# Normalised input, pooled mixing, three-branch gated attention, merge and output projection

A Trainium2 kernel in Tile, and a series of changes to it. Each change is traced through the code, then its result is given.

plan() lists 314 weight units in the order in which the host packs them, and the main loop takes one unit per step s. Each step loads raw weights up to AHEAD units ahead, cuts them into a high and a low float32r tile up to CUT units ahead (both up to five units further in the last steps), and then runs the unit's matmuls on TensorE into PSUM. Most of the remaining work (evacuation, rotary embedding, transposes, attention, merging) sits in generators in the lanes e, a, c, d and b; advance() gives the head of each lane one next per step, after the unit's matmuls. Most SBUF tiles share 46 slots of tag B and 8 of tag H, and PSUM tiles share the tags P, S and T. Semaphores follow from the tracked reads and writes of each tile in code order, so a read is ordered only behind writes that stand before it in that order.

## The inputs

The reference program's inputs, by name, type and shape:

~~~text
x: float32 [1, 256, 2048]
norm_w: float32 [1, 2048]
w_in: float32 [1, 2048, 9264]
pool_mix: float32 [1, 4, 256, 256]
pool_scale: float32 [1, 1024]
cmp_pe_k: float32 [1, 32, 128]
cmp_w1_k: float32 [1, 32, 128, 256]
cmp_w2_k: float32 [1, 256, 128]
cmp_pe_v: float32 [1, 32, 128]
cmp_w1_v: float32 [1, 32, 128, 256]
cmp_w2_v: float32 [1, 256, 128]
w_pool_out: float32 [1, 1024, 2048]
w_nsa_out: float32 [1, 2048, 2048]
w_merge: float32 [1, 2048, 4096]
b_merge: float32 [1, 4096]
w_out: float32 [1, 2048, 2048]
final_norm_w: float32 [2048]
~~~

## The kernel

This version passes the check below.

~~~python
import math
from collections import deque
import numpy as np
import concourse.bass as bass
import concourse.bacc as bacc
import concourse.tile as tile
from concourse import mybir
from concourse.bass_utils import run_bass_kernel_spmd
F32 = mybir.dt.float32
F32R = mybir.dt.float32r
BF16 = mybir.dt.bfloat16
AF = mybir.ActivationFunctionType
OP = mybir.AluOpType
AX = mybir.AxisListType
PSUM = bass.MemoryType.PSUM
D = 2048
S = 256
KT = D // 128
PW = 1024
NQ, NKV, GRP, HD = 16, 4, 4, 128
KVW = NKV * HD
CB, CS, CH = 32, 16, 256
NCMP = (S - CB) // CS + 1
WINDOWS = (2, 4, 8, 16)
EPS = 1e-6
NEG = -1e30
SCALE = HD ** -0.5
NBR = 3 * NQ
U0 = 0
GP0 = U0 + PW
Q0 = GP0 + PW
KC0 = Q0 + D
VC0 = KC0 + KVW
KS0 = VC0 + KVW
VS0 = KS0 + KVW
KW0 = VS0 + KVW
VW0 = KW0 + KVW
GN0 = VW0 + KVW
GB0 = GN0 + D
PCOLS = list(range(U0, U0 + PW)) + list(range(GP0, GP0 + PW)) + list(range(GB0, GB0 + NBR))
PCH = [(0, 420), (420, 840), (840, 1260), (1260, 1680), (1680, 2096)]
CONST = {}
_off = 0
for _n, _w in (("ident", 128), ("m0", 272), ("m1", 272), ("cos", 128), ("sin", 256), ("inval", 1),
               ("pair", 2), ("ccos", 64), ("csin", 128), ("psc", 8), ("pek", 32), ("pev", 32),
               ("w2k", 256), ("w2v", 256)):
    CONST[_n] = (_off, _off + _w)
    _off += _w
NCONST = _off + (_off % 2)
NB = 1056
def tables():
    half = HD // 2
    inv = (10000.0 ** (-np.arange(half, dtype=np.float64) / half)).astype(np.float32)
    def rot(pos):
        ang = (pos.astype(np.float32)[:, None] * inv[None, :]).astype(np.float64)
        return np.cos(ang).astype(np.float32), np.sin(ang).astype(np.float32)
    t = {}
    t["ident"] = np.eye(128, dtype=np.float32)
    q = np.arange(128)
    causal = np.where(q[None, :] <= q[:, None], 0.0, NEG).astype(np.float32)
    n = np.arange(16)
    end = n * CS + CB - 1
    cm = [np.where((end[None, :] <= (i * 128 + q)[:, None]) & (n < NCMP)[None, :], 0.0, NEG).astype(np.float32)
          for i in range(2)]
    t["m0"] = np.concatenate([cm[0], causal, causal], 1)
    t["m1"] = np.concatenate([cm[1], np.zeros((128, 256), np.float32)], 1)
    c, s = rot(np.arange(S))
    t["cos"] = np.concatenate([c[:128], c[128:]], 1)
    t["sin"] = np.concatenate([-s[:128], s[:128], -s[128:], s[128:]], 1)
    t["inval"] = (q < CB - 1).astype(np.float32)[:, None]
    rows = np.arange(128)
    g = (rows % 32) // 16
    t["pair"] = np.stack([g == 0, g == 1], 1).astype(np.float32)
    c, s = rot(np.arange(NCMP) * CS + CB - 1)
    c, s = np.repeat(c, NKV, 0), np.repeat(s, NKV, 0)
    pad = np.zeros((128 - NCMP * NKV, half), np.float32)
    t["ccos"] = np.concatenate([c, pad], 0)
    t["csin"] = np.concatenate([np.concatenate([-s, s], 1), np.concatenate([pad, pad], 1)], 0)
    tt = np.arange(S)
    band = np.zeros((128, 4, 384), np.float32)
    icnt = np.zeros((4, S), np.float32)
    for gi, w in enumerate(WINDOWS):
        cnt = np.minimum(tt + 1, w).astype(np.float32)
        m = ((tt[:, None] <= tt[None, :]) & (tt[:, None] > tt[None, :] - w)).astype(np.float32)
        m -= np.diag(cnt)
        band[:, gi, :256] = m[:128]
        band[:, gi, 256:] = m[128:, 128:]
        icnt[gi] = 1.0 / cnt
    t["band"] = band.reshape(128, 1536)
    t["icnt"] = np.ascontiguousarray(np.broadcast_to(icnt.reshape(1, 1024), (128, 1024)))
    return t
class Unit:
    def __init__(self, n, mm=None, pre=None, post=None):
        self.n, self.mm, self.pre, self.post = n, mm, pre, post
        self.off = 0
def units_of(kind, i):
    if kind == "mix":
        return 2
    return 4 if kind == "po" else 8
def chunk(kind, i=0):
    return [(kind, i, j) for j in range(units_of(kind, i))]
def plan():
    seq = []
    for two in zip(chunk("p", 0), chunk("p", 1)):
        seq += two
    for c in (("p", 2), ("mix", 0), ("p", 3), ("p", 4), ("kc", 0), ("vc", 0)):
        seq += chunk(*c)
    for w, pair in (("w1k", ("ks", "kw")), ("w1v", ("vs", "vw"))):
        big = chunk(pair[0]) + chunk(pair[1])
        for j, u in enumerate(chunk(w)):
            seq += big[2 * j:2 * j + 2] + [u]
    for i in range(4):
        for kind in ("gn", "q", "m", "po"):
            seq += chunk(kind, i)
    for c in (("m", 4), ("m", 5), ("no", 0), ("no", 1), ("m", 6), ("no", 2), ("m", 7), ("no", 3)):
        seq += chunk(*c)
    for i in range(4):
        seq += chunk("wo", i)
    return seq
KVCOL = {"kc": KC0, "vc": VC0, "ks": KS0, "kw": KW0, "vs": VS0, "vw": VW0}
def columns(kind, i):
    if kind == "p":
        return PCOLS[PCH[i][0]:PCH[i][1]]
    if kind in KVCOL:
        return slice(KVCOL[kind], KVCOL[kind] + KVW)
    if kind == "q":
        return slice(Q0 + i * 512, Q0 + i * 512 + 512)
    if kind == "gn":
        return slice(GN0 + i * 512, GN0 + i * 512 + 512)
    return slice(i * 512, i * 512 + 512)
def width(kind, i):
    return PCH[i][1] - PCH[i][0] if kind == "p" else 512
SOURCE = {"m": "w_merge", "po": "w_pool_out", "no": "w_nsa_out", "wo": "w_out"}
def pack_weights(a):
    packed = {}
    for kind, i, j in plan():
        if j:
            continue
        if kind == "mix":
            m = a["pool_mix"].reshape(4, 2, 128, 256).transpose(2, 0, 1, 3).reshape(128, 2, 1024)
            w = m.transpose(1, 0, 2)
        elif kind in ("w1k", "w1v"):
            w = a["cmp_w1_k" if kind == "w1k" else "cmp_w1_v"].reshape(2, 8, 2, 128, CH).transpose(1, 3, 2, 0, 4)
        else:
            w = a[SOURCE.get(kind, "w_in")]
            w = w.reshape(w.shape[-2], w.shape[-1])[:, columns(kind, i)]
            w = w.reshape(w.shape[0] // 256, 2, 128, -1).transpose(0, 2, 1, 3)
        packed[kind, i] = np.ascontiguousarray(w).reshape(w.shape[0], -1)
    return np.concatenate([packed[kind, i][j] for kind, i, j in plan()])
def body(nc, tc, d, out):
    wts, xT, xn, cst, bic, nwt, bmr, fnw = (d[k] for k in ("wts", "xT", "xn", "cst", "bic", "nwt", "bmr", "fnw"))
    sb = tc.alloc_tile_pool(name="sb", bufs=1)
    cp = tc.alloc_tile_pool(name="cp", bufs=1)
    pp = tc.alloc_tile_pool(name="pp", bufs=1, space=PSUM)
    def blk(dt, name):
        return sb.tile([128, NB], dt, tag="B", bufs=NBLK, name=name)
    def half(dt, name):
        return sb.tile([128, 512], dt, tag="H", bufs=NHALF, name=name)
    def small(cols, name, bufs=4):
        return sb.tile([128, cols], F32, tag=f"s{cols}", bufs=bufs, name=name)
    def psum(tag, name):
        return pp.tile([128, 512], F32, tag=tag, bufs={"P": 4, "S": 2, "T": 2}[tag], name=name)
    mm, act, dve, pool = nc.tensor.matmul, nc.scalar.activation, nc.vector, nc.gpsimd
    def split(hi, lo, src, scale=None, eng=None):
        if scale is None:
            act(hi, src, AF.Copy)
            (eng or dve).tensor_tensor(lo, src, hi.bitcast(F32), op=OP.subtract)
        else:
            act(hi, src, AF.Copy, scale=scale)
            dve.scalar_tensor_tensor(lo, src, scale, hi.bitcast(F32), op0=OP.mult, op1=OP.subtract)
    def split4(parts, srcs):
        for (hi, lo), x in zip(parts, srcs):
            act(hi, x, AF.Copy)
        for (hi, lo), x in zip(parts, srcs):
            dve.tensor_tensor(lo, x, hi.bitcast(F32), op=OP.subtract)
    def mm3(o, ah, al, bh, bl, start, stop):
        mm(o, ah, bh, start=start, stop=False)
        mm(o, ah, bl, start=False, stop=False)
        mm(o, al, bh, start=False, stop=stop)
    nw = cp.tile([128, KT], F32, name="nw")
    ct = cp.tile([128, NCONST], F32, name="ct")
    def C(name):
        a, b = CONST[name]
        return ct[:, a:b]
    rstd = cp.tile([128, 2], F32, name="rstd")
    cosr = cp.tile([128, 2, 64], F32, name="cosr")
    sinr = cp.tile([128, 2, 2, 64], F32, name="sinr")
    gates = cp.tile([128, NQ, 2, 3], F32, name="gates")
    ss2 = cp.tile([128, 2, 5], F32, name="ss2")
    lanes = {k: deque() for k in "eacdb"}
    def later(lane, gen):
        lanes[lane].append(gen)
    def advance():
        for qd in lanes.values():
            if qd:
                try:
                    next(qd[0])
                except StopIteration:
                    qd.popleft()
    def rsqrt(r, v):
        t = small(2, "rt")[:, :v.shape[1]]
        act(r, v, AF.Sqrt)
        dve.reciprocal(r, r)
        dve.tensor_tensor(t, r, r, op=OP.mult)
        dve.tensor_tensor(t, t, v, op=OP.mult)
        dve.tensor_scalar(t, t, -0.5, 1.5, op0=OP.mult, op1=OP.add)
        return t
    xh, xl = [], []
    def x_piece(j):
        st = half(F32, f"xs{j}")
        if j == 0:
            nc.scalar.dma_start(nw, nwt)
            nc.scalar.dma_start(st[:, :256], xT[j][:, :256])
            unit_load(0, 0)
            nc.sync.dma_start(st[:, 256:], xT[j][:, 256:])
            unit_load(0, 1)
        else:
            nc.sync.dma_start(st, xT[j])
        if j % 2 == 0:
            xh.append(blk(F32R, f"xh{j}"))
            xl.append(blk(F32R, f"xl{j}"))
        return st
    def x_split(j, st, k):
        kt = 2 * j + k
        o = (kt % 4) * 256
        split(xh[kt // 4][:, o:o + 256], xl[kt // 4][:, o:o + 256], st[:, k * 256:k * 256 + 256],
              scale=nw[:, kt:kt + 1])
    def xs(kt, tok):
        o = (kt % 4) * 256 + tok * 128
        return xh[kt // 4][:, o:o + 128], xl[kt // 4][:, o:o + 128]
    sq = cp.tile([128, 512], F32, name="sq")
    ones = cp.tile([128, 2], F32, name="ones")
    def x_square(j, st):
        if j == 0:
            pool.memset(ones, 1.0)
            act(sq, st, AF.Square)
        else:
            act(st, st, AF.Square)
            pool.tensor_tensor(sq, sq, st, op=OP.add)
    def warm():
        z = half(BF16, "zero")
        dve.memset(z, 0.0)
        ps = psum("T", "warm")
        for _ in range(NWARM):
            mm(ps, z[:, :128], z, start=True, stop=True)
    def norms():
        yield
        ps = psum("T", "nrm")
        for tok in range(2):
            for k in range(2):
                o = k * 256 + tok * 128
                mm(ps[:, tok * 2:tok * 2 + 2], sq[:, o:o + 128], ones, start=k == 0, stop=k == 1)
        v = small(2, "rv")
        dve.tensor_scalar(v, ps[:, :4].rearrange("p (t c) -> p t c", t=2)[:, :, 0], 1.0 / D, EPS,
                          op0=OP.mult, op1=OP.add)
        yield
        t = rsqrt(rstd, v)
        dve.tensor_tensor(rstd, rstd, t, op=OP.mult)
        yield
    def rope_tables():
        for tok in range(2):
            r = rstd[:, tok:tok + 1]
            dve.tensor_scalar(cosr[:, tok], C("cos")[:, tok * 64:tok * 64 + 64], r, None, op0=OP.mult)
            dve.tensor_scalar(sinr[:, tok].rearrange("p a b -> p (a b)"),
                              C("sin")[:, tok * 128:tok * 128 + 128], r, None, op0=OP.mult)
        yield
    uh = [None, None]
    ul = [None, None]
    gpn = [None, None]
    mixw = []
    gpT = []
    yph, ypl = [], []
    def evac_p(i, ps):
        c0, c1 = PCH[i]
        for tok in range(2):
            r = rstd[:, tok:tok + 1]
            a, b = c0, min(c1, PW)
            if a < b:
                if uh[tok] is None:
                    uh[tok], ul[tok] = blk(F32R, f"uh{tok}"), blk(F32R, f"ul{tok}")
                split(uh[tok][:, a:b], ul[tok][:, a:b], ps[tok][:, :b - a], scale=r)
                if b < c1:
                    yield
            a, b = max(c0, PW), min(c1, 2 * PW)
            if a < b:
                if gpn[tok] is None:
                    gpn[tok] = blk(F32, f"gpn{tok}")
                act(gpn[tok][:, a - PW:b - PW], ps[tok][:, a - c0:b - c0], AF.Silu, scale=r)
            a, b = 2 * PW, c1
            if a < b:
                act(gates[:, :, tok, :], ps[tok][:, a - c0:b - c0].rearrange("p (h b) -> p h b", b=3),
                    AF.Sigmoid, scale=r)
            if tok == 0:
                yield
        if i == 2:
            later("a", pool_sums())
        if i == 4:
            later("a", pool_mix())
    plh, pll = [], []
    bt = []
    def pool_load():
        bt.extend(blk(F32, f"bt{k}") for k in range(3))
        for k, w in enumerate((1024, 512, 1024)):
            nc.sync.dma_start(bt[k][:, :w], bic[k][:, :w])
    def pool_bands():
        r1 = blk(F32R, "r1")
        r2 = blk(F32R, "r2")
        act(r1[:, :1024], bt[0][:, :1024], AF.Copy)
        act(r2[:, :512], bt[1][:, :512], AF.Copy)
        bt[:2] = [r1, r2]
        yield
    def pool_sums():
        r1, r2, ic = bt
        bt.clear()
        yield
        t = None
        for j in range(9):
            if j:
                split(plh[-1][:, o], pll[-1][:, o], t, eng=pool)
            if j == 8:
                break
            g = j // 2
            ps = psum("T", f"pp{j}")[:, :256]
            c = slice(j * 128, j * 128 + 128)
            mm(ps, uh[0][:, c], r1[:, g * 256:g * 256 + 256], start=True, stop=False)
            mm(ps, ul[0][:, c], r1[:, g * 256:g * 256 + 256], start=False, stop=False)
            mm(ps[:, 128:], uh[1][:, c], r2[:, g * 128:g * 128 + 128], start=False, stop=False)
            mm(ps[:, 128:], ul[1][:, c], r2[:, g * 128:g * 128 + 128], start=False, stop=True)
            t = half(F32, f"pt{j}")[:, :256]
            dve.tensor_tensor(t, ps, ic[:, g * 256:g * 256 + 256], op=OP.mult)
            if j % 4 == 0:
                plh.append(blk(F32R, f"plh{j}"))
                pll.append(blk(F32R, f"pll{j}"))
            o = slice((j % 4) * 256, (j % 4) * 256 + 256)
            yield
    def pool_mix():
        yield
        for j in range(8):
            ps = psum("T", f"gt{j}")
            for tok in range(2):
                nc.tensor.transpose(ps[:, tok * 128:tok * 128 + 128], gpn[tok][:, j * 128:j * 128 + 128], C("ident"))
            if j % 4 == 0:
                gpT.append(blk(F32, f"gpT{j}"))
            act(gpT[-1][:, (j % 4) * 256:(j % 4) * 256 + 256], ps[:, :256], AF.Copy, scale=C("psc")[:, j:j + 1])
            if j % 2:
                yield
        t = None
        for j in range(9):
            if j:
                split(yph[-1][:, o], ypl[-1][:, o], t, eng=pool)
            if j == 8:
                break
            g, dt = divmod(j, 2)
            ps = psum("T", f"mz{j}")[:, :256]
            for c2 in range(2):
                k = g * 2 + c2
                wh, wl = mixw[k // 4]
                o = (k % 4) * 256 + dt * 128
                ah, al = wh[:, o:o + 128], wl[:, o:o + 128]
                o = (k % 4) * 256
                mm3(ps, ah, al, plh[k // 4][:, o:o + 256], pll[k // 4][:, o:o + 256], c2 == 0, c2 == 1)
            t = half(F32, f"yt{j}")[:, :256]
            o = slice((j % 4) * 256, (j % 4) * 256 + 256)
            dve.tensor_tensor(t, ps, gpT[j // 4][:, o], op=OP.mult)
            if j % 4 == 0:
                yph.append(blk(F32R, f"yph{j}"))
                ypl.append(blk(F32R, f"ypl{j}"))
            yield
    KTt = [blk(F32R, f"KT{h}") for h in range(NKV)]
    Vt = {}
    cst_ = {}
    vstk = cp.tile([96, NKV, 128], F32R, name="vstk")
    def kth(h, a, b):
        return KTt[h][:, a:b], KTt[h][:, 528 + a:528 + b]
    def rope(ps, tok, name):
        a, b = half(F32, name + "a"), half(F32, name + "b")
        v = ps.rearrange("p (h e c) -> p h e c", h=4, e=2)
        bv = b.rearrange("p (h e c) -> p h e c", h=4, e=2)
        cb = cosr[:, tok][:, None, :].to_broadcast([128, 8, 64])
        dve.tensor_tensor(a.rearrange("p (h c) -> p h c", c=64), ps.rearrange("p (h c) -> p h c", c=64), cb, op=OP.mult)
        for e in range(2):
            sbv = sinr[:, tok, e][:, None, :].to_broadcast([128, 4, 64])
            dve.tensor_tensor(bv[:, :, e], v[:, :, 1 - e], sbv, op=OP.mult)
        pool.tensor_tensor(a, a, b, op=OP.add)
        return a
    def evac_ck(kind, ps):
        nat = []
        for tok in range(2):
            t = half(F32, f"{kind}n{tok}")
            act(t, ps[tok], AF.Copy, scale=rstd[:, tok:tok + 1])
            nat.append(t)
            if tok == 0:
                yield
        later("c", comp_in(kind, nat))
    def comp_in(kind, nat):
        A = [blk(F32, f"{kind}A{i}") for i in range(2)]
        st = [blk(F32R, f"{kind}S{i}") for i in range(4)]
        cst_[kind] = st
        pe = C("pek" if kind == "kc" else "pev")
        for tok in range(2):
            ps = psum("T", f"{kind}t{tok}")
            for h in range(4):
                nc.tensor.transpose(ps[:, h * 128:h * 128 + 128], nat[tok][:, h * 128:h * 128 + 128], C("ident"))
            yield
            pv = ps.rearrange("p (h j r) -> p h j r", h=4, r=16)
            for w in range(2):
                j0, j1 = (0, 8 - tok) if w == 0 else (1 - tok, 8)
                n0 = tok * 8 + j0 - w
                o = A[w][:, :960].rearrange("p (r n h) -> p h n r", r=16, h=4)
                for h in range(4):
                    dve.tensor_tensor(o[:, h, n0:n0 + j1 - j0, :], pv[:, h, j0:j1, :],
                                      pe[:, w * 16:w * 16 + 16][:, None, :].to_broadcast([128, j1 - j0, 16]), op=OP.add)
            yield
        for w in range(2):
            for hf in range(2):
                s = st[w * 2 + hf][:, :960].rearrange("p (r m) -> p r m", m=120)
                a = A[w][:, hf * 480:hf * 480 + 480].rearrange("p (r m) -> p r m", m=60)
                split(s[:, :, :60], s[:, :, 60:], a, eng=pool)
            yield
    def mm_w1(kind, j, ps, hl):
        wh, wl = hl
        st = cst_["kc" if kind == "w1k" else "vc"]
        for k in range(2):
            r = 2 * j + k
            for w in range(2):
                s = st[w * 2 + r // 8][:, (r % 8) * 120:(r % 8) * 120 + 120]
                o = k * 512 + w * 256
                mm(ps[:120, :256], s, wh[:, o:o + 256], start=(r == 0 and w == 0), stop=False)
                mm(ps[:120, :256], s, wl[:, o:o + 256], start=False, stop=(r == 15 and w == 1))
    def comp_out(kind, ps):
        sfx = kind[-1]
        t = half(F32, f"c{sfx}o")
        act(t[:120, :256], ps[:120, :256], AF.Copy)
        yield
        yield
        pt = psum("T", f"c{sfx}t")
        for f in range(2):
            nc.tensor.transpose(pt[:, f * 120:f * 120 + 120], t[:120, f * 128:f * 128 + 128], C("ident")[:120, :120])
        pv = pt[:, :240].rearrange("p (f a m) -> p f a m", f=2, a=2)
        t1 = half(F32, f"c{sfx}1")
        h1 = t1[:, :120].rearrange("p (f m) -> p f m", f=2)
        act(h1, pv[:, :, 0], AF.Copy)
        dve.tensor_tensor(h1, pv[:, :, 1], h1, op=OP.add)
        yield
        w2 = C("w2" + sfx)
        if sfx == "k":
            act(h1, h1, AF.Silu)
            yield
            yield
            po = psum("T", "cko")
            for f in range(2):
                mm(po[:60, :128], h1[:, f], w2[:, f * 128:f * 128 + 128], start=f == 0, stop=f == 1)
            kr = half(F32, "ckr")
            x = po[:60, :128]
            cb = C("ccos")[:60, None, :].to_broadcast([60, 2, 64])
            dve.tensor_tensor(kr[:60, :128].rearrange("p (e c) -> p e c", e=2), x.rearrange("p (e c) -> p e c", e=2), cb,
                              op=OP.mult)
            for e in range(2):
                dve.tensor_tensor(kr[:60, 128 + e * 64:192 + e * 64], x[:, 64 - e * 64:128 - e * 64],
                                  C("csin")[:60, e * 64:e * 64 + 64], op=OP.mult)
            dve.tensor_tensor(kr[:60, :128], kr[:60, :128], kr[:60, 128:256], op=OP.add)
            yield
            yield
            pt = psum("T", "ckT")
            nc.tensor.transpose(pt[:, :60], kr[:60, :128], C("ident")[:60, :60])
            pv = pt[:, :60].rearrange("p (n h) -> p h n", h=4)
            split4([kth(h, 0, 15) for h in range(4)], [pv[:, h] for h in range(4)])
            for h in range(4):
                hi, lo = kth(h, 15, 16)
                dve.memset(hi.bitcast(F32), 0.0)
                dve.memset(lo.bitcast(F32), 0.0)
            yield
        else:
            hv = half(F32, "cvh")
            hs = blk(F32, "cvs")
            hvv = hv[:, :120].rearrange("p (f n h) -> p f n h", f=2, h=4)
            act(hv[:, :120].rearrange("p (f m) -> p f m", f=2), h1, AF.Silu)
            hsv = hs[:, :768].rearrange("p (f h c n) -> p f h c n", f=2, h=4, n=16)
            dve.memset(hs[:, :768], 0.0)
            for f in range(2):
                for h in range(4):
                    dve.tensor_copy(hsv[:, f, h, :, :15], hvv[:, f, :, h][:, None, :].to_broadcast([128, 6, 15]))
            yield
            yield
            po = psum("T", "cvo")
            for h in range(4):
                for f in range(2):
                    mm(po[:96, h * 128:h * 128 + 128], hs[:, f * 384 + h * 96:f * 384 + h * 96 + 96],
                       w2[:, f * 128:f * 128 + 128], start=f == 0, stop=f == 1)
            vf = vstk.rearrange("p h e -> p (h e)")
            act(vf, po[:96], AF.Copy)
            dve.tensor_tensor(vf[32:64], po[32:64], vf[32:64].bitcast(F32), op=OP.subtract)
            yield
    def evac_k(kind, ps):
        b = 0 if kind == "ks" else 1
        rot = []
        for tok in range(2):
            rot.append(rope(ps[tok], tok, f"{kind}r{tok}"))
            if tok == 0:
                yield
        later("a", keys(kind, b, rot))
    def keys(kind, b, rot):
        yield
        for tok in range(2):
            pt = psum("T", f"{kind}T{tok}")
            for h in range(4):
                nc.tensor.transpose(pt[:, h * 128:h * 128 + 128], rot[tok][:, h * 128:h * 128 + 128], C("ident"))
            a = 16 + tok * 256 + b * 128
            split4([kth(h, a, a + 128) for h in range(4)], [pt[:, h * 128:h * 128 + 128] for h in range(4)])
            if tok == 0:
                yield
    def evac_v(kind, ps):
        b = 0 if kind == "vs" else 1
        for tok in range(2):
            t = Vt[tok, b] = blk(F32R, f"V{tok}{b}")
            split(t[:, :512], t[:, 512:1024], ps[tok], scale=rstd[:, tok:tok + 1])
            if tok == 0:
                yield
    qTt, gnT = {}, {}
    def evac_q(i, ps):
        rot = []
        for tok in range(2):
            rot.append(rope(ps[tok], tok, f"q{i}r{tok}"))
            if tok == 0:
                yield
        later("a", queries(i, rot))
    def queries(i, rot):
        yield
        qTt[i] = (blk(F32R, f"qh{i}"), blk(F32R, f"ql{i}"))
        for tok in range(2):
            pt = psum("T", f"qT{i}{tok}")
            for h in range(4):
                nc.tensor.transpose(pt[:, h * 128:h * 128 + 128], rot[tok][:, h * 128:h * 128 + 128], C("ident"))
            hi, lo = (x[:, :1024].rearrange("p (h t) -> p h t", h=4)[:, :, tok * 128:tok * 128 + 128] for x in qTt[i])
            split(hi, lo, pt.rearrange("p (h t) -> p h t", h=4))
            if tok == 0:
                yield
        for pr in range(2):
            later("b", attend(i, pr))
    def evac_gn(i, ps):
        nat = []
        for tok in range(2):
            t = half(F32, f"gn{i}{tok}")
            act(t, ps[tok], AF.Silu, scale=rstd[:, tok:tok + 1])
            nat.append(t)
        yield
        later("a", gate_t(i, nat))
    def gate_t(i, nat):
        yield
        gnT[i] = blk(F32, f"gnT{i}")
        for tok in range(2):
            pt = psum("T", f"gT{i}{tok}")
            for h in range(4):
                nc.tensor.transpose(pt[:, h * 128:h * 128 + 128], nat[tok][:, h * 128:h * 128 + 128], C("ident"))
            act(gnT[i][:, :1024].rearrange("p (h t) -> p h t", h=4)[:, :, tok * 128:tok * 128 + 128],
                pt.rearrange("p (h t) -> p h t", h=4), AF.Copy)
            yield
    yTt = {}
    def attend(hk, pr):
        nm = f"{hk}{pr}"
        Cn = small(192, f"Cn{nm}", bufs=2)
        Cv = Cn.rearrange("p (i c g n) -> p i c g n", i=2, c=3, g=2)
        P1h, P1l, P0 = blk(F32R, f"P1h{nm}"), blk(F32R, f"P1l{nm}"), blk(F32R, f"P0{nm}")
        v1h, v1l = (x[:, :1024].rearrange("p (k g q) -> p k g q", k=4, g=2) for x in (P1h, P1l))
        v0h, v0l = (P0[:, a:a + 512].rearrange("p (k g q) -> p k g q", k=2, g=2) for a in (0, 512))
        qh, ql = qTt[hk]
        Ss, cfs = {}, {}
        SC = ((0, 0, 272, 0, C("m0")), (1, 0, 272, 272, C("m1")), (1, 272, 528, 544, C("m0")[:, 16:]))
        def scores(g, js):
            hd = pr * 2 + g
            if g not in Ss:
                Ss[g] = blk(F32, f"S{nm}{g}")
            Sg = Ss[g]
            for j in js:
                tok, a, b, o, m = SC[j]
                ps = psum("S", f"S{nm}{g}{j}")[:, :b - a]
                qo = hd * 256 + tok * 128
                kh, kl = kth(hk, a, b)
                mm3(ps, qh[:, qo:qo + 128], ql[:, qo:qo + 128], kh, kl, True, True)
                dve.tensor_tensor(Sg[:, o:o + b - a], ps, m, op=OP.add)
        def probs(g):
            Sg = Ss[g]
            mx = small(6, f"mx{nm}{g}")
            sm = small(6, f"sm{nm}{g}")
            dve.tensor_reduce(mx[:, 1:3], Sg[:, 16:272].rearrange("p (b k) -> p b k", b=2), axis=AX.X, op=OP.max)
            t1 = Sg[:, 288:800].rearrange("p (k b c) -> p b k c", k=2, b=2)
            dve.tensor_reduce(mx[:, 4:6], t1, axis=AX.XY, op=OP.max)
            cc = Sg[:, :544].rearrange("p (i c) -> p i c", i=2)[:, :, :16]
            dve.tensor_reduce(mx.rearrange("p (i b) -> p i b", i=2)[:, :, 0], cc, axis=AX.X, op=OP.max)
            dve.tensor_scalar(mx, mx, -1e29, -SCALE, op0=OP.max, op1=OP.mult)
            cfs[g] = mx, sm
        def expo(g):
            Sg = Ss[g]
            mx, sm = cfs[g]
            for i in range(2):
                for b in range(3):
                    k = i * 3 + b
                    s = part(Sg, i, b)
                    act(s, s, AF.Exp, bias=mx[:, k:k + 1], scale=SCALE, accum_out=sm[:, k:k + 1])
        def part(Sg, i, b):
            if b == 0:
                return Sg[:, i * 272:i * 272 + 16]
            if i == 0:
                return Sg[:, b * 128 - 112:b * 128 + 16]
            return Sg[:, 288:800].rearrange("p (k b c) -> p b k c", k=2, b=2)[:, b - 1]
        def weigh(g):
            Sg, sm = Ss[g], cfs[g][1]
            dve.tensor_tensor(sm[:, 0:1], sm[:, 0:1], C("inval"), op=OP.add)
            dve.reciprocal(sm, sm)
            dve.tensor_tensor(sm, sm, gates[:, hk * 4 + pr * 2 + g].rearrange("p i b -> p (i b)"), op=OP.mult)
            for i in range(2):
                dve.tensor_scalar(Cv[:, i, :, g], part(Sg, i, 0)[:, None, :].to_broadcast([128, 3, 16]),
                                  sm[:, i * 3:i * 3 + 1], None, op0=OP.mult)
                for b in range(1, 3):
                    s = part(Sg, i, b)
                    dve.tensor_scalar(s, s, sm[:, i * 3 + b:i * 3 + b + 1], None, op0=OP.mult)
        def turn1(g):
            Sg = Ss[g]
            p1 = psum("T", f"p1{nm}{g}")
            for k in range(4):
                nc.tensor.transpose(p1[:, k * 128:k * 128 + 128], Sg[:, 288 + k * 128:416 + k * 128], C("ident"))
            split(v1h[:, :, g], v1l[:, :, g], p1.rearrange("p (k q) -> p k q", k=4))
        def turn0(g):
            Sg = Ss[g]
            p0 = psum("T", f"p0{nm}{g}")
            for k in range(2):
                nc.tensor.transpose(p0[:, k * 128:k * 128 + 128], Sg[:, 16 + k * 128:144 + k * 128], C("ident"))
            split(v0h[:, :, g], v0l[:, :, g], p0[:, :256].rearrange("p (k q) -> p k q", k=2))
        if pr == 0:
            yield
            yield
        scores(0, (0, 1))
        yield
        scores(0, (2,))
        probs(0)
        yield
        expo(0)
        yield
        scores(1, (0, 1))
        yield
        scores(1, (2,))
        probs(1)
        yield
        weigh(0)
        expo(1)
        yield
        yield
        turn1(0)
        yield
        turn0(0)
        weigh(1)
        yield
        yield
        turn1(1)
        yield
        turn0(1)
        yield
        pc = psum("T", f"pc{nm}")
        for i in range(2):
            nc.tensor.transpose(pc[:96, i * 128:i * 128 + 128], Cn[:, i * 96:i * 96 + 96], C("ident"))
        Pc = half(F32R, f"Pc{nm}")
        Pv = Pc[:96].rearrange("p (i g q) -> p i g q", i=2, g=2)
        pcv = pc[:96, :256].rearrange("p (i q) -> p i q", i=2)
        for g in range(2):
            act(Pv[:, :, g], pcv, AF.Copy, scale=C("pair")[:96, g:g + 1])
            dve.scalar_tensor_tensor(Pv[64:96, :, g], pcv[64:96], C("pair")[64:96, g:g + 1],
                                     Pv[64:96, :, g].bitcast(F32), op0=OP.mult, op1=OP.subtract)
        later("d", values(hk, pr, Pv, v0h, v0l, v1h, v1l))
    def values(hk, pr, Pv, v0h, v0l, v1h, v1l):
        nm = f"{hk}{pr}"
        yield
        yield
        po = psum("T", f"po{nm}")
        pov = po.rearrange("p (g t) -> p g t", g=2)
        hs = slice(hk * 128, hk * 128 + 128)
        hs2 = slice(512 + hk * 128, 640 + hk * 128)
        for i in range(2):
            o = pov[:, :, i * 128:i * 128 + 128]
            mm(o, vstk[:, hk], Pv[:, i], start=True, stop=False)
            n = 2 * (i + 1)
            vh, vl = (v0h, v0l) if i == 0 else (v1h, v1l)
            for k in range(n):
                V = Vt[k // 2, k % 2]
                mm3(o, V[:, hs], V[:, hs2], vh[:, k], vl[:, k], False, k == n - 1)
        yield
        if pr == 0:
            yTt[hk] = (blk(F32R, f"yh{hk}"), blk(F32R, f"yl{hk}"))
        t = half(F32, f"y{nm}")
        cs = slice(pr * 512, pr * 512 + 512)
        dve.tensor_tensor(t, po, gnT[hk][:, cs], op=OP.mult)
        yield
        split(yTt[hk][0][:, cs], yTt[hk][1][:, cs], t, eng=pool)
    gm = {}
    merged = {}
    mh, ml = [], []
    bbt = {}
    def load_bias(i):
        bbt[i] = half(F32, f"bb{i}")
        nc.sync.dma_start(bbt[i], bmr[:, i * 512:i * 512 + 512].to_broadcast([128, 512]))
    def evac_m(i, ps):
        bb = bbt.pop(i)
        gm[i] = blk(F32, f"gm{i}")
        for tok in range(2):
            t = gm[i][:, tok * 512:tok * 512 + 512]
            dve.scalar_tensor_tensor(t, ps[tok], rstd[:, tok:tok + 1], bb, op0=OP.mult, op1=OP.add)
            yield
        t = gm[i][:, :1024]
        act(t, t, AF.Sigmoid)
    def evac_po(i, ps):
        g = gm.pop(i)
        for tok in range(2):
            if i % 2 == 0:
                merged[tok, i // 2] = blk(F32, f"mg{tok}{i}")
            dve.tensor_tensor(merged[tok, i // 2][:, (i % 2) * 512:(i % 2) * 512 + 512], ps[tok],
                              g[:, tok * 512:tok * 512 + 512], op=OP.mult)
            if tok == 0:
                yield
    def evac_no(i, ps):
        g = gm.pop(4 + i)
        for tok in range(2):
            t = g[:, tok * 512:tok * 512 + 512]
            m = merged[tok, i // 2][:, (i % 2) * 512:(i % 2) * 512 + 512]
            dve.tensor_tensor(t, ps[tok], t, op=OP.mult)
            pool.tensor_tensor(m, m, t, op=OP.add)
            if tok == 0:
                yield
        later("a", merge_t(i))
    def merge_t(i):
        yield
        mh.append(blk(F32R, f"mh{i}"))
        ml.append(blk(F32R, f"ml{i}"))
        for tok in range(2):
            m = merged[tok, i // 2]
            pt = psum("T", f"mT{i}{tok}")
            for h in range(4):
                o = (i % 2) * 512 + h * 128
                nc.tensor.transpose(pt[:, h * 128:h * 128 + 128], m[:, o:o + 128], C("ident"))
            hi, lo = (x[i][:, :1024].rearrange("p (h t) -> p h t", h=4)[:, :, tok * 128:tok * 128 + 128] for x in (mh, ml))
            split(hi, lo, pt.rearrange("p (h t) -> p h t", h=4))
            if tok == 0:
                yield
    fn = []
    ot = {}
    xrt = {}
    vs_ = {}
    def load_res(i):
        if not fn:
            act(small(1, "warm"), rstd[:, :1], AF.Sqrt)
            for k in range(2):
                f = blk(F32, f"fn{k}")
                nc.sync.dma_start(f[:, :1024], fnw[:, k * 1024:k * 1024 + 1024].to_broadcast([128, 1024]))
                fn.append(f)
        xrt[i] = blk(F32, f"xr{i}")
        nc.sync.dma_start(xrt[i][:, :1024].rearrange("p (t c) -> p t c", t=2),
                          xn.rearrange("(t p) c -> p t c", p=128)[:, :, i * 512:i * 512 + 512])
    def residual(i, tok, ps, a, b, eng):
        if (tok, i // 2) not in ot:
            ot[tok, i // 2] = blk(F32, f"ot{tok}{i}")
        c = slice((i % 2) * 512 + a, (i % 2) * 512 + b)
        o = ot[tok, i // 2][:, c]
        xr = xrt[i][:, tok * 512 + a:tok * 512 + b]
        k = 4 if a else i
        dve.tensor_tensor(xr, ps, xr, op=OP.add)
        def rest():
            act(ps, xr, AF.Square, accum_out=ss2[:, tok, k:k + 1])
            eng.tensor_tensor(o, xr, fn[i // 2][:, c], op=OP.mult)
        return rest
    def evac_wo(i, ps):
        rest = [residual(i, tok, ps[tok], 0, 512, pool) for tok in range(2)]
        for f in rest:
            yield
            f()
    def begin(tok, n):
        v = vs_[tok] = small(1, f"fv{tok}")
        dve.tensor_reduce(v, ss2[:, tok, :n], axis=AX.X, op=OP.add)
        dve.tensor_scalar(v, v, 1.0 / D, EPS, op0=OP.mult, op1=OP.add)
    def finish(tok, n):
        v, r = vs_[tok], small(1, f"fr{tok}")
        dve.tensor_scalar(v, ss2[:, tok, n:n + 1], 1.0 / D, v, op0=OP.mult, op1=OP.add)
        act(r, v, AF.Sqrt)
        t = small(1, f"ft{tok}")
        dve.reciprocal(r, r)
        dve.scalar_tensor_tensor(t, r, v, r, op0=OP.mult, op1=OP.mult)
        dve.tensor_scalar(t, t, -0.5, 1.5, op0=OP.mult, op1=OP.add)
        for k in range(4):
            o = ot[tok, k // 2][:, k % 2 * 512:k % 2 * 512 + 512]
            dve.tensor_scalar(o, o, r, t, op0=OP.mult, op1=OP.mult)
            nc.sync.dma_start(out[tok * 128:tok * 128 + 128, k * 512:k * 512 + 512], o)
    def act_of(kind, kt, tok):
        if kind == "po":
            h, l, k = yph[kt // 4], ypl[kt // 4], kt % 4
        elif kind == "no":
            (h, l), k = yTt[kt // 4], kt % 4
        elif kind == "wo":
            h, l, k = mh[kt // 4], ml[kt // 4], kt % 4
        else:
            return xs(kt, tok)
        o = k * 256 + tok * 128
        return h[:, o:o + 128], l[:, o:o + 128]
    def chunk_units(kind, i):
        w = width(kind, i)
        nk = 8 if kind == "po" else 16
        last = kind == "wo" and i == 3
        ps = {}
        held = []
        def mm_tok(j, hl, k, tok, a=0, b=w):
            wh, wl = hl
            if (tok, a) not in ps:
                ps[tok, a] = psum("S" if (kind, i) == ("p", 1) else "P", f"{kind}{i}{tok}{a}")
            kt = 2 * j + k
            ah, al = act_of(kind, kt, tok)
            mm3(ps[tok, a][:, :b - a], ah, al, wh[:, k * w + a:k * w + b], wl[:, k * w + a:k * w + b],
                kt == 0, kt == nk - 1)
        def mk(j):
            def f(hl):
                for k in range(2):
                    for tok in range(1 if last else 2):
                        mm_tok(j, hl, k, tok)
                if last:
                    held.append((j, hl))
            return f
        evac = {"p": evac_p, "q": evac_q, "gn": evac_gn, "m": evac_m, "po": evac_po, "no": evac_no, "wo": evac_wo}
        def post():
            if last:
                begin(0, 3)
                residual(3, 0, ps[0, 0], 0, 512, dve)()
                finish(0, 3)
                for a in (0, 256):
                    for j, hl in held:
                        for k in range(2):
                            mm_tok(j, hl, k, 1, a, a + 256)
                    residual(3, 1, ps[1, a][:, :256], a, a + 256, dve)()
                    if a == 0:
                        begin(1, 4)
                finish(1, 4)
                return
            p = [ps[t, 0][:, :w] for t in range(2)]
            if kind in evac:
                later("e", evac[kind](i, p))
            else:
                later("e", (evac_ck if kind in ("kc", "vc") else evac_k if kind in ("ks", "kw") else evac_v)(kind, p))
        pre = {"m": load_bias, "wo": load_res}.get(kind)
        n = units_of(kind, i)
        return [Unit(2 * w, mk(j), pre if j == 2 else None, post if j == n - 1 else None) for j in range(n)]
    def w1_units(kind):
        box = []
        def mk(j):
            def f(hl):
                if not box:
                    box.append(psum("S", kind))
                mm_w1(kind, j, box[0], hl)
            return f
        def post():
            later("c", comp_out(kind, box[0]))
        return [Unit(1024, mk(j), None, post if j == 7 else None) for j in range(8)]
    made = {}
    units = []
    for kind, i, j in plan():
        if (kind, i) not in made:
            if kind == "mix":
                made[kind, i] = [Unit(1024, mixw.append) for _ in range(2)]
            elif kind in ("w1k", "w1v"):
                made[kind, i] = w1_units(kind)
            else:
                made[kind, i] = chunk_units(kind, i)
        units.append(made[kind, i][j])
        units[-1].i = i
    off = 0
    for u in units:
        u.off = off
        off += 128 * u.n
    N = len(units)
    raw, hl, xst, xsq = {}, {}, {}, []
    def unit_load(s, k=None):
        u = units[s]
        if s not in raw:
            raw[s] = blk(F32, f"w{s}")
        c = slice(0, u.n) if k is None else slice(k * u.n // 2, (k + 1) * u.n // 2)
        nc.sync.dma_start(raw[s][:, c], wts[u.off:u.off + 128 * u.n].rearrange("(p n) -> p n", p=128)[:, c])
    def load(s):
        if s >= N:
            return
        if s < 16 and s % 2 == 0:
            xst[s] = x_piece(s // 2)
        if s:
            unit_load(s)
        if s == 24:
            nc.sync.dma_start(ct, cst)
        if s == 18:
            pool_load()
        if units[s].pre:
            units[s].pre(units[s].i)
    def cut(s):
        if s >= N:
            return
        u = units[s]
        h, l = blk(F32R, f"h{s}"), blk(F32R, f"l{s}")
        r = raw.pop(s)
        n = u.n // 2
        st = xst.pop(s, None)
        if s == 0:
            for k in range(2):
                o = slice(k * n, k * n + n)
                dve.tensor_copy(h[:, o], r[:, o])
                x_split(0, st, k)
                dve.tensor_tensor(l[:, o], r[:, o], h[:, o].bitcast(F32), op=OP.subtract)
        else:
            if st is not None:
                for k in range(2):
                    x_split(s // 2, st, k)
            split(h[:, :u.n], l[:, :u.n], r[:, :u.n])
        if s % 2 and s < 16:
            x_square(s // 2, xsq.pop())
        if st is not None:
            xsq.append(st)
        hl[s] = (h, l)
    warm()
    loaded = cutted = 0
    for s in range(N):
        more = min(max(0, (s - (N - 28)) // 3), 5)
        while loaded <= min(s + AHEAD + more, N - 1):
            load(loaded)
            loaded += 1
        while cutted <= min(s + CUT + more, N - 1):
            cut(cutted)
            cutted += 1
        u = units[s]
        u.mm(hl.pop(s))
        if s == 14:
            later("e", norms())
        if s == 34:
            later("c", rope_tables())
        if s == 20:
            later("a", pool_bands())
        if u.post:
            u.post()
        advance()
    assert not any(lanes.values()), "work left over"
    for p in (pp, cp, sb):
        p.release()
NBLK = 46
NHALF = 8
NWARM = 8
AHEAD = 6
CUT = 3
def build():
    nc = bacc.Bacc("TRN2", target_bir_lowering=False, num_devices=1, dynamic_dma_scratch_size=1024)
    return nc
def kernel(**inputs):
    a = {k: np.asarray(v) for k, v in inputs.items()}
    t = tables()
    x = a["x"].reshape(S, D)
    arrays = {}
    arrays["wts"] = pack_weights(a)
    arrays["xT"] = np.ascontiguousarray(x.T.reshape(8, 2, 128, S).transpose(0, 2, 1, 3)).reshape(8, 128, 512)
    arrays["xn"] = np.ascontiguousarray(x)
    t["psc"] = np.ascontiguousarray(a["pool_scale"].reshape(8, 128).T)
    t["pek"] = np.ascontiguousarray(a["cmp_pe_k"].reshape(CB, HD).T)
    t["pev"] = np.ascontiguousarray(a["cmp_pe_v"].reshape(CB, HD).T)
    t["w2k"] = np.ascontiguousarray(a["cmp_w2_k"].reshape(2, 128, HD).transpose(1, 0, 2)).reshape(128, 256)
    t["w2v"] = np.ascontiguousarray(a["cmp_w2_v"].reshape(2, 128, HD).transpose(1, 0, 2)).reshape(128, 256)
    cst = np.zeros((128, NCONST), np.float32)
    for k, (lo, hi) in CONST.items():
        cst[:, lo:hi] = t[k]
    arrays["cst"] = cst
    band = t["band"].reshape(128, 4, 384)
    bic = np.zeros((3, 128, 1024), np.float32)
    bic[0] = band[:, :, :256].reshape(128, 1024)
    bic[1, :, :512] = band[:, :, 256:].reshape(128, 512)
    bic[2] = t["icnt"]
    arrays["bic"] = bic
    arrays["nwt"] = np.ascontiguousarray(a["norm_w"].reshape(KT, 128).T)
    arrays["bmr"] = np.ascontiguousarray(a["b_merge"].reshape(1, 2 * D))
    arrays["fnw"] = np.ascontiguousarray(a["final_norm_w"].reshape(1, D))
    nc = build()
    d = {k: nc.dram_tensor(k, v.shape, F32, kind="ExternalInput").ap() for k, v in arrays.items()}
    out = nc.dram_tensor("out", (S, D), F32, kind="ExternalOutput").ap()
    with tile.TileContext(nc) as tc:
        with tc.manual_schedule():
            body(nc, tc, d, out)
    r = run_bass_kernel_spmd(nc, [arrays], core_ids=[0])
    return r.results[0]["out"].reshape(1, S, D)
~~~

## The check

Each version is built for the chip and then run in the instruction-level simulator with its race detector on. The run must end, and the outputs must be finite and agree with the reference within bounds. A version can fail by a data race (a PSUM bank conflict among them), a semaphore race, a deadlock, NaN or inf, wrong values, a read of memory that it has not written, or a refusal by the build. The simulator fills memory that was never written with NaN and refuses most reads of bytes that still belong to an earlier tile. Tile gives a tile its slot at its first write; tiles of one tag take their slots in the order in which the code first writes them, while other ready work may be reordered; a deadlock over slots is found when the kernel is built.

## Change 1, to the kernel above

~~~diff
--- before.py
+++ after.py
@@ -110,7 +110,7 @@
         for j, u in enumerate(chunk(w)):
             seq += big[2 * j:2 * j + 2] + [u]
     for i in range(4):
-        for kind in ("gn", "q", "m", "po"):
+        for kind in ("q", "gn", "m", "po"):
             seq += chunk(kind, i)
     for c in (("m", 4), ("m", 5), ("no", 0), ("no", 1), ("m", 6), ("no", 2), ("m", 7), ("no", 3)):
         seq += chunk(*c)
@@ -205,6 +205,19 @@
         dve.tensor_tensor(t, t, v, op=OP.mult)
         dve.tensor_scalar(t, t, -0.5, 1.5, op0=OP.mult, op1=OP.add)
         return t
+    def turn(name, srcs, dst):
+        r = blk(F32, name + "R")
+        for tok, src in enumerate(srcs):
+            dve.transpose(r[:, tok * 512:tok * 512 + 512].rearrange("p (b h j) -> p h b j", b=4, h=4),
+                          src.rearrange("p (h b j) -> p h b j", h=4, b=4))
+        yield
+        rv = r[:, :1024].rearrange("p (k b x) -> p k b x", k=2, b=4)
+        dv = dst[:, :1024].rearrange("p (k a x) -> p k a x", k=2, a=4)
+        for a in range(4):
+            for b in range(4):
+                nc.sync.dma_start(dv[32 * b:32 * b + 32, :, a], rv[32 * a:32 * a + 32, :, b])
+    def by_head(g):
+        return g[:, :1024].rearrange("p (c h j) -> p h c j", h=4, j=32)
     xh, xl = [], []
     def x_piece(j):
         st = half(F32, f"xs{j}")
@@ -687,7 +700,8 @@
             yTt[hk] = (blk(F32R, f"yh{hk}"), blk(F32R, f"yl{hk}"))
         t = half(F32, f"y{nm}")
         cs = slice(pr * 512, pr * 512 + 512)
-        dve.tensor_tensor(t, po, gnT[hk][:, cs], op=OP.mult)
+        dve.tensor_tensor(t.rearrange("p (g c j) -> p g c j", g=2, j=32), po.rearrange("p (g c j) -> p g c j", g=2, j=32),
+                          by_head(gnT[hk])[:, pr * 2:pr * 2 + 2], op=OP.mult)
         yield
         split(yTt[hk][0][:, cs], yTt[hk][1][:, cs], t, eng=pool)
     gm = {}
~~~

The change places each q chunk before its gn chunk, defines the helpers turn and by_head, and makes values read gnT[hk] through by_head. Two things are to be checked: whether the column order in which gate_t writes gnT[hk] is the one by_head assumes, and whether gnT[hk] is written before values reads it under the new chunk order.

gate_t views its target as "p (h t) -> p h t" with h=4 over 1024 columns, so the gate of head h at token t lands in column h*256 + t. by_head views the same columns as "p (c h j) -> p h c j" with h=4 and j=32, and so takes column c*128 + h*32 + j for head h and token c*32 + j. The two agree only where 224*h = 96*c, that is at h=0, c=0 and at h=3, c=7: 2 of the 32 blocks. Head 1 at token 0 is read from column 32, which holds head 0 at token 32. turn is defined, but no line calls it, so nothing else writes gnT.

If q ends at step P, gn ends at P+8 and gate_t writes gnT[i] at P+10 and P+11. attend(i, 0) advances from P+3 to P+17, and the product in values comes at P+21, so the tile is complete when it is read.

The product therefore multiplies po by gates of other heads and tokens. The split into yTt and the no matmuls carry finite but wrong numbers to the output.

Verdict: it gives wrong values.

Result: the version gave wrong values.

~~~text
output 0 (1, 256, 2048): relative error 1.568e-01 (under 2e-2 is asked for); farthest at (0, 0, 1896): -0.38896676898002625 for -1.5845462083816528
~~~

## Change 2, to the kernel above

~~~diff
--- before.py
+++ after.py
@@ -110,7 +110,7 @@
         for j, u in enumerate(chunk(w)):
             seq += big[2 * j:2 * j + 2] + [u]
     for i in range(4):
-        for kind in ("gn", "q", "m", "po"):
+        for kind in ("q", "gn", "m", "po"):
             seq += chunk(kind, i)
     for c in (("m", 4), ("m", 5), ("no", 0), ("no", 1), ("m", 6), ("no", 2), ("m", 7), ("no", 3)):
         seq += chunk(*c)
~~~

The change swaps two kinds in plan, so that in each of the four rounds the q chunk comes before the gn chunk. Two things are to be checked: whether gate_t has written gnT[i] by the time values for the same i reads it, and whether the slots of tags B and H are freed in time for the first writes in the new order.

advance() gives the head of each lane one next per step, and a round lasts 28 steps. If q ends at step P, queries runs from P+1 to P+3, and attend(i, 0) makes its 15 advances from P+3 to P+17. gn ends at P+8, and gate_t writes gnT[i] at P+10 and P+11. values multiplies by it at P+21 and, for pr 1, at P+34, so both reads stand behind both writes. pack_weights follows the same plan(), so the weights move along.

In code order, tag H holds at most three live tiles of 8 in the rounds. Tag B is fullest in round 3, where 30 tiles last: 8 of xh and xl, 4 KTt, 4 Vt, 4 of yph and ypl, 4 merged, 6 of yTt. Attention, gnT and gm add at most 8, and the weights at most 12 (four raw, four pairs h and l). In code order that makes 50 against 46.

A first write short of a slot waits. The three units already cut need no new B tile for their matmuls; these release 6 slots, more than the 4 missing, so each such wait likely ends.

Verdict: it passes the check.

Result: the version passed the check.

## Change 3, to the kernel above

~~~diff
--- before.py
+++ after.py
@@ -205,6 +205,19 @@
         dve.tensor_tensor(t, t, v, op=OP.mult)
         dve.tensor_scalar(t, t, -0.5, 1.5, op0=OP.mult, op1=OP.add)
         return t
+    def turn(name, srcs, dst):
+        r = blk(F32, name + "R")
+        for tok, src in enumerate(srcs):
+            dve.transpose(r[:, tok * 512:tok * 512 + 512].rearrange("p (b h j) -> p h b j", b=4, h=4),
+                          src.rearrange("p (h b j) -> p h b j", h=4, b=4))
+        yield
+        rv = r[:, :1024].rearrange("p (k b x) -> p k b x", k=2, b=4)
+        dv = dst[:, :1024].rearrange("p (k a x) -> p k a x", k=2, a=4)
+        for a in range(4):
+            for b in range(4):
+                nc.sync.dma_start(dv[32 * b:32 * b + 32, :, a], rv[32 * a:32 * a + 32, :, b])
+    def by_head(g):
+        return g[:, :1024].rearrange("p (c h j) -> p h c j", h=4, j=32)
     xh, xl = [], []
     def x_piece(j):
         st = half(F32, f"xs{j}")
@@ -335,15 +348,12 @@
             yield
     def pool_mix():
         yield
-        for j in range(8):
-            ps = psum("T", f"gt{j}")
-            for tok in range(2):
-                nc.tensor.transpose(ps[:, tok * 128:tok * 128 + 128], gpn[tok][:, j * 128:j * 128 + 128], C("ident"))
-            if j % 4 == 0:
-                gpT.append(blk(F32, f"gpT{j}"))
-            act(gpT[-1][:, (j % 4) * 256:(j % 4) * 256 + 256], ps[:, :256], AF.Copy, scale=C("psc")[:, j:j + 1])
-            if j % 2:
-                yield
+        for k in range(2):
+            gpT.append(blk(F32, f"gpT{k}"))
+            yield from turn(f"gp{k}", [gpn[tok][:, k * 512:k * 512 + 512] for tok in range(2)], gpT[k])
+            yield
+        for _ in range(TURN - 1):
+            yield
         t = None
         for j in range(9):
             if j:
@@ -361,7 +371,8 @@
                 mm3(ps, ah, al, plh[k // 4][:, o:o + 256], pll[k // 4][:, o:o + 256], c2 == 0, c2 == 1)
             t = half(F32, f"yt{j}")[:, :256]
             o = slice((j % 4) * 256, (j % 4) * 256 + 256)
-            dve.tensor_tensor(t, ps, gpT[j // 4][:, o], op=OP.mult)
+            dve.scalar_tensor_tensor(t.rearrange("p (c x) -> p c x", c=8), ps.rearrange("p (c x) -> p c x", c=8),
+                                     C("psc")[:, j:j + 1], by_head(gpT[j // 4])[:, j % 4], op0=OP.mult, op1=OP.mult)
             if j % 4 == 0:
                 yph.append(blk(F32R, f"yph{j}"))
                 ypl.append(blk(F32R, f"ypl{j}"))
@@ -501,14 +512,15 @@
         later("a", keys(kind, b, rot))
     def keys(kind, b, rot):
         yield
-        for tok in range(2):
-            pt = psum("T", f"{kind}T{tok}")
-            for h in range(4):
-                nc.tensor.transpose(pt[:, h * 128:h * 128 + 128], rot[tok][:, h * 128:h * 128 + 128], C("ident"))
-            a = 16 + tok * 256 + b * 128
-            split4([kth(h, a, a + 128) for h in range(4)], [pt[:, h * 128:h * 128 + 128] for h in range(4)])
-            if tok == 0:
-                yield
+        g = blk(F32, f"{kind}T")
+        yield from turn(kind, rot, g)
+        for _ in range(TURN):
+            yield
+        runs = [[KTt[h][:, z + 16 + b * 128:z + 400 + b * 128] for z in (0, 528)] for h in range(4)]
+        split4([[runs_of(t) for t in pair] for pair in runs],
+               [by_head(g)[:, h].rearrange("p (k a) j -> p k a j", k=2) for h in range(4)])
+    def runs_of(t):
+        return t.rearrange("p (k a j) -> p k a j", a=4, j=32)[:, ::2]
     def evac_v(kind, ps):
         b = 0 if kind == "vs" else 1
         for tok in range(2):
@@ -527,14 +539,11 @@
     def queries(i, rot):
         yield
         qTt[i] = (blk(F32R, f"qh{i}"), blk(F32R, f"ql{i}"))
-        for tok in range(2):
-            pt = psum("T", f"qT{i}{tok}")
-            for h in range(4):
-                nc.tensor.transpose(pt[:, h * 128:h * 128 + 128], rot[tok][:, h * 128:h * 128 + 128], C("ident"))
-            hi, lo = (x[:, :1024].rearrange("p (h t) -> p h t", h=4)[:, :, tok * 128:tok * 128 + 128] for x in qTt[i])
-            split(hi, lo, pt.rearrange("p (h t) -> p h t", h=4))
-            if tok == 0:
-                yield
+        g = blk(F32, f"qT{i}")
+        yield from turn(f"q{i}", rot, g)
+        for _ in range(TURN):
+            yield
+        split(*(x[:, :1024].rearrange("p (h c j) -> p h c j", h=4, j=32) for x in qTt[i]), by_head(g))
         for pr in range(2):
             later("b", attend(i, pr))
     def evac_gn(i, ps):
@@ -548,13 +557,7 @@
     def gate_t(i, nat):
         yield
         gnT[i] = blk(F32, f"gnT{i}")
-        for tok in range(2):
-            pt = psum("T", f"gT{i}{tok}")
-            for h in range(4):
-                nc.tensor.transpose(pt[:, h * 128:h * 128 + 128], nat[tok][:, h * 128:h * 128 + 128], C("ident"))
-            act(gnT[i][:, :1024].rearrange("p (h t) -> p h t", h=4)[:, :, tok * 128:tok * 128 + 128],
-                pt.rearrange("p (h t) -> p h t", h=4), AF.Copy)
-            yield
+        yield from turn(f"gn{i}", nat, gnT[i])
     yTt = {}
     def attend(hk, pr):
         nm = f"{hk}{pr}"
@@ -687,7 +690,8 @@
             yTt[hk] = (blk(F32R, f"yh{hk}"), blk(F32R, f"yl{hk}"))
         t = half(F32, f"y{nm}")
         cs = slice(pr * 512, pr * 512 + 512)
-        dve.tensor_tensor(t, po, gnT[hk][:, cs], op=OP.mult)
+        dve.tensor_tensor(t.rearrange("p (g c j) -> p g c j", g=2, j=32), po.rearrange("p (g c j) -> p g c j", g=2, j=32),
+                          by_head(gnT[hk])[:, pr * 2:pr * 2 + 2], op=OP.mult)
         yield
         split(yTt[hk][0][:, cs], yTt[hk][1][:, cs], t, eng=pool)
     gm = {}
@@ -729,16 +733,12 @@
         yield
         mh.append(blk(F32R, f"mh{i}"))
         ml.append(blk(F32R, f"ml{i}"))
-        for tok in range(2):
-            m = merged[tok, i // 2]
-            pt = psum("T", f"mT{i}{tok}")
-            for h in range(4):
-                o = (i % 2) * 512 + h * 128
-                nc.tensor.transpose(pt[:, h * 128:h * 128 + 128], m[:, o:o + 128], C("ident"))
-            hi, lo = (x[i][:, :1024].rearrange("p (h t) -> p h t", h=4)[:, :, tok * 128:tok * 128 + 128] for x in (mh, ml))
-            split(hi, lo, pt.rearrange("p (h t) -> p h t", h=4))
-            if tok == 0:
-                yield
+        g = blk(F32, f"mT{i}")
+        o = (i % 2) * 512
+        yield from turn(f"m{i}", [merged[tok, i // 2][:, o:o + 512] for tok in range(2)], g)
+        for _ in range(TURN):
+            yield
+        split(*(x[i][:, :1024].rearrange("p (h c j) -> p h c j", h=4, j=32) for x in (mh, ml)), by_head(g))
     fn = []
     ot = {}
     xrt = {}
@@ -942,6 +942,7 @@
 NHALF = 8
 NWARM = 8
 AHEAD = 6
+TURN = 4
 CUT = 3
 def build():
     nc = bacc.Bacc("TRN2", target_bir_lowering=False, num_devices=1, dynamic_dma_scratch_size=1024)
~~~

The change replaces the TensorE transposes in pool_mix, keys, queries, gate_t and merge_t with turn, a block transpose on VectorE followed by sixteen DMAs, with TURN steps of delay at most sites. Two things are to be checked: whether mh[3] and ml[3] are written before the first wo chunk reads them, and whether yTt[3] is fully written before the first no chunk reads it.

Chunk no 0 takes steps 234 to 241 and wo 0 takes 282 to 289, and each step runs u.mm before advance(). evac_no(3) queues merge_t(3) at step 282; its block transposes come at 283, its DMAs at 284, and after the TURN = 4 yields its split comes at 288. Unit 6 of wo 0 reads mh[3] and ml[3] in the matmuls of step 288, ahead of that split. This is a fault, but it stands 47 steps behind the next one.

q 3 ends at step 205. queries transposes at 207, issues its DMAs at 208, and splits at 212, where attend(3, 0) starts. Its 15 advances end at 226, and the 13 of attend(3, 1) end at 239. values(3, 0) writes columns 0:512 of yh3 at 231; values(3, 1) runs from 240 to 244 and writes columns 512:1024 at 244.

Unit 7 of no 0, with kt 14 and 15, reads columns 512:1024 of yh3 at step 241. No write of them stands earlier in the code, so nothing holds the matmul back. Those bytes still belong to the slot's earlier tile, and the read breaks here first.

Verdict: it reads memory that it has not written, or goes out of bounds.

Result: the version read memory that it had not written, or went out of bounds.

~~~text
RuntimeError: Attempt to read data for sbuf tensor yh3_6094 (id: 981) accessed memory that's potentially conflicting with
  - P1l30_5564 (line 156, 
~~~

## Change 4, on top of change 2

~~~diff
--- before.py
+++ after.py
@@ -114,7 +114,12 @@
             seq += chunk(kind, i)
     for c in (("m", 4), ("m", 5), ("no", 0), ("no", 1), ("m", 6), ("no", 2), ("m", 7), ("no", 3)):
         seq += chunk(*c)
-    for i in range(4):
+    a, b = chunk("wo", 0), chunk("wo", 1)
+    seq += a[:2]
+    for j in range(6):
+        seq += [b[j], a[j + 2]]
+    seq += b[6:]
+    for i in range(2, 4):
         seq += chunk("wo", i)
     return seq
 KVCOL = {"kc": KC0, "vc": VC0, "ks": KS0, "kw": KW0, "vs": VS0, "vw": VW0}
@@ -205,6 +210,19 @@
         dve.tensor_tensor(t, t, v, op=OP.mult)
         dve.tensor_scalar(t, t, -0.5, 1.5, op0=OP.mult, op1=OP.add)
         return t
+    def turn(name, srcs, dst):
+        r = blk(F32, name + "R")
+        for tok, src in enumerate(srcs):
+            dve.transpose(r[:, tok * 512:tok * 512 + 512].rearrange("p (b h j) -> p h b j", b=4, h=4),
+                          src.rearrange("p (h b j) -> p h b j", h=4, b=4))
+        yield
+        rv = r[:, :1024].rearrange("p (k b x) -> p k b x", k=2, b=4)
+        dv = dst[:, :1024].rearrange("p (k a x) -> p k a x", k=2, a=4)
+        for a in range(4):
+            for b in range(4):
+                nc.sync.dma_start(dv[32 * b:32 * b + 32, :, a], rv[32 * a:32 * a + 32, :, b])
+    def by_head(g):
+        return g[:, :1024].rearrange("p (c h j) -> p h c j", h=4, j=32)
     xh, xl = [], []
     def x_piece(j):
         st = half(F32, f"xs{j}")
@@ -335,15 +353,12 @@
             yield
     def pool_mix():
         yield
-        for j in range(8):
-            ps = psum("T", f"gt{j}")
-            for tok in range(2):
-                nc.tensor.transpose(ps[:, tok * 128:tok * 128 + 128], gpn[tok][:, j * 128:j * 128 + 128], C("ident"))
-            if j % 4 == 0:
-                gpT.append(blk(F32, f"gpT{j}"))
-            act(gpT[-1][:, (j % 4) * 256:(j % 4) * 256 + 256], ps[:, :256], AF.Copy, scale=C("psc")[:, j:j + 1])
-            if j % 2:
-                yield
+        for k in range(2):
+            gpT.append(blk(F32, f"gpT{k}"))
+            yield from turn(f"gp{k}", [gpn[tok][:, k * 512:k * 512 + 512] for tok in range(2)], gpT[k])
+            yield
+        for _ in range(TURN - 1):
+            yield
         t = None
         for j in range(9):
             if j:
@@ -527,14 +542,11 @@
     def queries(i, rot):
         yield
         qTt[i] = (blk(F32R, f"qh{i}"), blk(F32R, f"ql{i}"))
-        for tok in range(2):
-            pt = psum("T", f"qT{i}{tok}")
-            for h in range(4):
-                nc.tensor.transpose(pt[:, h * 128:h * 128 + 128], rot[tok][:, h * 128:h * 128 + 128], C("ident"))
-            hi, lo = (x[:, :1024].rearrange("p (h t) -> p h t", h=4)[:, :, tok * 128:tok * 128 + 128] for x in qTt[i])
-            split(hi, lo, pt.rearrange("p (h t) -> p h t", h=4))
-            if tok == 0:
-                yield
+        g = blk(F32, f"qT{i}")
+        yield from turn(f"q{i}", rot, g)
+        for _ in range(TURN):
+            yield
+        split(*(x[:, :1024].rearrange("p (h c j) -> p h c j", h=4, j=32) for x in qTt[i]), by_head(g))
         for pr in range(2):
             later("b", attend(i, pr))
     def evac_gn(i, ps):
@@ -548,13 +560,7 @@
     def gate_t(i, nat):
         yield
         gnT[i] = blk(F32, f"gnT{i}")
-        for tok in range(2):
-            pt = psum("T", f"gT{i}{tok}")
-            for h in range(4):
-                nc.tensor.transpose(pt[:, h * 128:h * 128 + 128], nat[tok][:, h * 128:h * 128 + 128], C("ident"))
-            act(gnT[i][:, :1024].rearrange("p (h t) -> p h t", h=4)[:, :, tok * 128:tok * 128 + 128],
-                pt.rearrange("p (h t) -> p h t", h=4), AF.Copy)
-            yield
+        yield from turn(f"gn{i}", nat, gnT[i])
     yTt = {}
     def attend(hk, pr):
         nm = f"{hk}{pr}"
@@ -687,7 +693,8 @@
             yTt[hk] = (blk(F32R, f"yh{hk}"), blk(F32R, f"yl{hk}"))
         t = half(F32, f"y{nm}")
         cs = slice(pr * 512, pr * 512 + 512)
-        dve.tensor_tensor(t, po, gnT[hk][:, cs], op=OP.mult)
+        dve.tensor_tensor(t.rearrange("p (g c j) -> p g c j", g=2, j=32), po.rearrange("p (g c j) -> p g c j", g=2, j=32),
+                          by_head(gnT[hk])[:, pr * 2:pr * 2 + 2], op=OP.mult)
         yield
         split(yTt[hk][0][:, cs], yTt[hk][1][:, cs], t, eng=pool)
     gm = {}
@@ -729,16 +736,12 @@
         yield
         mh.append(blk(F32R, f"mh{i}"))
         ml.append(blk(F32R, f"ml{i}"))
-        for tok in range(2):
-            m = merged[tok, i // 2]
-            pt = psum("T", f"mT{i}{tok}")
-            for h in range(4):
-                o = (i % 2) * 512 + h * 128
-                nc.tensor.transpose(pt[:, h * 128:h * 128 + 128], m[:, o:o + 128], C("ident"))
-            hi, lo = (x[i][:, :1024].rearrange("p (h t) -> p h t", h=4)[:, :, tok * 128:tok * 128 + 128] for x in (mh, ml))
-            split(hi, lo, pt.rearrange("p (h t) -> p h t", h=4))
-            if tok == 0:
-                yield
+        g = blk(F32, f"mT{i}")
+        o = (i % 2) * 512
+        yield from turn(f"m{i}", [merged[tok, i // 2][:, o:o + 512] for tok in range(2)], g)
+        for _ in range(TURN):
+            yield
+        split(*(x[i][:, :1024].rearrange("p (h c j) -> p h c j", h=4, j=32) for x in (mh, ml)), by_head(g))
     fn = []
     ot = {}
     xrt = {}
@@ -942,6 +945,7 @@
 NHALF = 8
 NWARM = 8
 AHEAD = 6
+TURN = 4
 CUT = 3
 def build():
     nc = bacc.Bacc("TRN2", target_bir_lowering=False, num_devices=1, dynamic_dma_scratch_size=1024)
~~~

The change interleaves the first two wo chunks and replaces the TensorE transposes in pool_mix, queries, gate_t and merge_t with turn. Two things are to be checked: whether the product with gpT in pool_mix uses the column order turn writes and includes the psc scale, and whether merge_t(3) has written mh[3] and ml[3] before a wo unit reads them.

turn transposes 32×32 blocks and copies them so that dst column c*128 + h*32 + j holds token c*32 + j of column block h, the order that by_head undoes. In pool_mix the product is still "dve.tensor_tensor(t, ps, gpT[j // 4][:, o], op=OP.mult)", with o starting at (j % 4)*256. Column t of ps is token t of block j, but column (j % 4)*256 + t of gpT is another block and token. For j=1, t=0 it is column 256, so c=2 and h=0: token 64 of block 0. Only 2 of 32 blocks per gpT tile coincide.

The removed act was also the one line that applied C("psc"), so the pool scale is now missing from the same product. All 1024 columns of gpT are written, so the result is finite.

merge_t(3) splits into mh[3] and ml[3] at step 288. In the interleaved order unit 6 of wo 0, the first with kt 12, runs at step 293, so this place holds. The values, queries and merge_t reads go through by_head. The wrong products enter yph and ypl, and po carries them into the output.

Verdict: it gives wrong values.

Result: the version gave wrong values.

~~~text
output 0 (1, 256, 2048): relative error 3.487e-01 (under 2e-2 is asked for); farthest at (0, 186, 784): 0.24463559687137604 for 2.0889832973480225
~~~
